# A change to a kernel

A Trainium2 kernel in raw Bass. Each change is traced through the code before it is run; then its result is given, and at the end why.

## The inputs

From the reference program:

~~~python
D_MODEL = 1024
BATCH = 1
SEQ = 1024
DEPTH = 1
DEC_BATCH = 8
DEC_SEQ = 16
PAST_LEN = 128
CHUNK = 64
Q_BLOCK = 128
HEAD_DIM = 64
SB_HEADS = 8
FOX_HEADS = 8
SB_WIDTH = SB_HEADS * HEAD_DIM
FOX_WIDTH = FOX_HEADS * HEAD_DIM
IN_WIDTH = 3 * SB_WIDTH + 3 * FOX_WIDTH + FOX_HEADS
N_GROUPS = 4
EXPERTS_PER_GROUP = 4
N_EXPERTS = N_GROUPS * EXPERTS_PER_GROUP
TOP_K = 2
EXPERT_HIDDEN = 256
N_MOD = 6
RMS_EPS = 1e-6
kernel_name = 'stickbreak_fox_hmoe_stream_step'
_drawn_inputs = setup_inputs
def setup_inputs(seed: int = 0) -> dict:
    key = jax.random.key(seed)
    ks = jax.random.split(key, 32)
    f32 = jnp.float32
    def nrm(k, shape, scale):
        return jax.random.normal(k, shape, f32) * scale
    d = D_MODEL
    return {
        'x_prompt': nrm(ks[0], (BATCH, SEQ, d), 1.0),
        'x_sample': nrm(ks[1], (DEC_BATCH, DEC_SEQ, d), 1.0),
        'cache_sb_k': nrm(ks[2], (DEPTH, DEC_BATCH, SB_HEADS, PAST_LEN, HEAD_DIM), 1.0),
        'cache_sb_v': nrm(ks[3], (DEPTH, DEC_BATCH, SB_HEADS, PAST_LEN, HEAD_DIM), 1.0),
        'cache_fox_k': nrm(ks[4], (DEPTH, DEC_BATCH, FOX_HEADS, PAST_LEN, HEAD_DIM), 1.0),
        'cache_fox_v': nrm(ks[5], (DEPTH, DEC_BATCH, FOX_HEADS, PAST_LEN, HEAD_DIM), 1.0),
        'cache_fox_logf': jax.nn.log_sigmoid(2.0 + nrm(ks[6], (DEPTH, DEC_BATCH, FOX_HEADS, PAST_LEN), 1.0)),
        'c_prompt': nrm(ks[7], (BATCH, d), 1.0),
        'c_sample': nrm(ks[8], (DEC_BATCH, d), 1.0),
        'w_ada': nrm(ks[9], (DEPTH, d, N_MOD * d), d ** -0.5),
        'b_ada': nrm(ks[10], (DEPTH, N_MOD * d), 0.01),
        'g_mix': 1.0 + nrm(ks[11], (DEPTH, d), 0.02),
        'w_in': nrm(ks[12], (DEPTH, d, IN_WIDTH), d ** -0.5),
        'b_f': 2.0 + nrm(ks[13], (DEPTH, FOX_HEADS), 0.1),
        'w_ba': nrm(ks[14], (DEPTH, SB_WIDTH, d), SB_WIDTH ** -0.5),
        'w_bb': nrm(ks[15], (DEPTH, FOX_WIDTH, d), FOX_WIDTH ** -0.5),
        'w_gate': nrm(ks[16], (DEPTH, d, 2 * d), d ** -0.5),
        'b_gate': nrm(ks[17], (DEPTH, 2 * d), 0.01),
        'w_out': nrm(ks[18], (DEPTH, d, d), d ** -0.5),
        'g_moe': 1.0 + nrm(ks[19], (DEPTH, d), 0.02),
        'w_rg': nrm(ks[20], (DEPTH, d, N_GROUPS), d ** -0.5),
        'b_rg': nrm(ks[21], (DEPTH, N_GROUPS), 0.01),
        'w_re': nrm(ks[22], (DEPTH, d, N_EXPERTS), d ** -0.5),
        'b_re': nrm(ks[23], (DEPTH, N_EXPERTS), 0.01),
        'w1': nrm(ks[24], (DEPTH, N_EXPERTS, d, EXPERT_HIDDEN), d ** -0.5),
        'w3': nrm(ks[25], (DEPTH, N_EXPERTS, d, EXPERT_HIDDEN), d ** -0.5),
        'w2': nrm(ks[26], (DEPTH, N_EXPERTS, EXPERT_HIDDEN, d), EXPERT_HIDDEN ** -0.5),
        'g_final': 1.0 + nrm(ks[27], (d,), 0.02),
    }
def setup_inputs(seed=0):
    import zlib
    import numpy as np
    out = dict(_drawn_inputs(seed))
    spreads = {}
    factors = {'b_gate': 22.662,
     'b_rg': 55.438,
     'b_re': 60.634,
     'g_final': 30.141,
     'g_mix': 2.779,
     'cache_fox_logf': 2.843,
     'g_moe': 3.749}
    for name, (base, spread) in spreads.items():
        noise = np.random.default_rng([zlib.crc32(name.encode()), seed]).standard_normal(out[name].shape)
        drawn = base * np.exp(spread * noise) if base else spread * noise
        out[name] = __import__('jax').numpy.asarray(drawn.astype(out[name].dtype))
    for name, factor in factors.items():
        out[name] = (out[name] * factor).astype(out[name].dtype)
    return out
~~~

## The kernel

This version passes the check below. Parts that the changes do not touch are left out, as marked.

~~~python
import concourse.bass as bass
from concourse import mybir
from contextlib import ExitStack
F32 = mybir.dt.float32
F32R = mybir.dt.float32r
BF16 = mybir.dt.bfloat16
I32 = mybir.dt.int32
ACT = mybir.ActivationFunctionType
ALU = mybir.AluOpType
AX = mybir.AxisListType.X
P = 128
D = 1024
KD = D // P
SEQ = 1024
NB, NQ, PAST = 8, 16, 128
T = SEQ + NB * NQ
TT = T // P
# ... lines 18 to 21 left out
PASTS = NB * PAST
SB_Q, SB_K, SB_V = 0, 512, 1024
FX_Q, FX_K, FX_V, FX_F = 1536, 2048, 2560, 3072
# ... lines 25 to 31 stand in the diff
    def __init__(self, sem, base=0):
        self.sem, self.base, self.n = sem, base, 0
    def inc(self, ins):
# ... lines 35 to 41 left out
def program(nc, x_prompt, x_sample, cache_sb_k, cache_sb_v, cache_fox_k, cache_fox_v, cache_fox_logf,
            c_prompt, c_sample, w_ada, b_ada, g_mix, w_in, b_f, w_ba, w_bb, w_gate, b_gate, w_out,
            g_moe, w_rg, b_rg, w_re, b_re, w1, w3, w2, g_final,
            y_prompt, y_sample, sbk_p, sbv_p, fxk_p, fxv_p, lf_p, sbk_s, sbv_s, fxk_s, fxv_s, lf_s):
    scratch = lambda name, shape, dt=F32: nc.dram_tensor(name, shape, dt, kind="Internal").ap()
    ada_d = scratch("ada_d", (6, NB + 1, D))
# ... lines 48 to 53 left out
    x1_d = scratch("x1_d", (T, D))
    h2_d = scratch("h2_d", (T, D))
    moe_d = scratch("moe_d", (T + P, D))
# ... lines 57 to 62 left out
        def sem(name):
            taken.append(nc.alloc_semaphore(f"{stage}_{name}"))
            return taken[-1]
        if stage != "all":
            ctx.callback(give_back)
        sb = lambda name, shape, dt=F32: ctx.enter_context(nc.sbuf_tensor(f"{stage}_{name}", shape, dt))
        return sb, sem
    with top:
        sb, sem = holder(top, "all")
        ident = sb("ident", [P, P])
# ... lines 73 to 77 left out
        G = top.enter_context(nc.psum_tensor("G", [P, 6, 512], F32))
        TB = top.enter_context(nc.psum_tensor("TB", [P, 2, 512], F32))
        def stage_pre(hhi, hlo, wvhi, wvlo, z):
            ctx = ExitStack()
            with ctx:
# ... lines 83 to 172 left out
                def _(pool):
# ... lines 174 to 176 left out
                    step.then_wait(pool, pool.affine_select(out=ident[:], in_=ident[:], compare_op=ALU.not_equal, fill=1.0, base=0,
# ... lines 178 to 181 left out
                def _(pe):
# ... lines 183 to 188 left out
                    pe.transpose(G[:, 5, 0:NV], vrow[:, :], ident[0:NV, 0:NV]).then_inc(vec_turned, 1)
# ... lines 190 to 202 left out
                    def turn_ada(n):
                        pe.wait_ge(ada_row, n + 1)
                        pe.transpose(TB[:, n % 2, P:2 * P], ada[n % 2][:], ident[:]).then_inc(ada_turned, 1)
# ... lines 206 to 383 left out
        def stage_project(hhi, hlo, wvhi, wvlo, z, first_q, first_in, last_gate, last_out, rows, cached, h_plain):
            ctx = ExitStack()
            with ctx:
                sb, sem = holder(ctx, "proj")
                right = lambda name, shape, dt=F32: ctx.enter_context(nc.sbuf_tensor(f"proj_{name}", shape, dt, side="right"))
                KH, TH = KD // 2, T // 2
                HC = TH // 2
                RAWS, RING, AHEAD = 3, 4, 3
                def block_of(name, **side):
                    with nc.sbuf_tensor(f"proj_{name}", [P, 2, KH, TH], F32, **side) as plain:
# ... lines 394 to 431 left out
                STEPS = [(p, m) for p in range(NP) for m in range(7)]
                NS = len(STEPS)
                part = lambda b, j, t: b[:, j * KH:(j + 1) * KH, t * TH:(t + 1) * TH]
# ... lines 435 to 449 left out
                def ready_before(s, i, half):
                    adds = copies = 0
                    first = s - STEPS[s][1]
# ... lines 453 to 461 left out
                SIGMOIDS = [(0, 1, 4), (1, 0, 5), (1, 1, 6), (0, 0, 7)]
# ... lines 463 to 469 left out
                def row(p, i):
                    return last_gate[:] if p == NP - 1 and i == 0 else rows[:, 2 * (p % 2) + i, :]
# ... lines 472 to 679 left out
                def _(act):
# ... lines 681 to 722 left out
                    def sigmoid(p, n):
                        i, half, step = SIGMOIDS[n]
# ... lines 725 to 759 left out
                def _(dve):
# ... lines 761 to 783 left out
                    def forget():
# ... lines 785 to 791 left out
                        for b in range(NB):
                            lo, new = SEQ + b * PAST, SEQ + PASTS + b * NQ
# ... lines 794 to 799 left out
                    def low_wide(c):
                        dve.wait_ge(wide_hi, c + 1)
                        flat = lambda b: b[:, 2 * c:2 * c + 2, :].rearrange("p k n -> p (k n)")
# ... lines 803 to 867 left out
        def stage_items(yhi, ylo, first_q, first_in, last_out, early, ada_raw):
            ctx = ExitStack()
            with ctx:
# ... lines 871 to 875 left out
                ks = [first_q[:, 1, :], sb("ks1", [P, T])[:]]
# ... lines 877 to 900 left out
                A_UNITS = [(r, half) for r in (2, 3, 4) for half in both]
# ... lines 902 to 974 left out
                def _(sp):
# ... lines 976 to 980 left out
                    def load_past(pr):
                        f, u, j = pr // PAIRS, pr % PAIRS, pr % 2
                        sp.dma_start(kc[j][:], kc_d[pr]).then_inc(kc_in[j], 16)
                        new = qk_d[8 * f + u, :, SEQ:T].rearrange("p (b i) -> p b i", i=NQ)
# ... lines 985 to 996 left out
                    def load_f(pr):
                        u, j = pr % PAIRS, pr % 2
                        for e in both:
                            h, row = 2 * u + e, fb[j][:, e, :]
# ... lines 1001 to 1013 left out
                    def load_a(n):
                        r, half = A_UNITS[n]
# ... lines 1016 to 1018 left out
                    def store_a(n):
                        r, half = A_UNITS[n]
                        sp.wait_ge(a_ready, n + 1)
                        for j in range(4):
                            col = half * 512 + j * P
# ... lines 1024 to 1070 left out
                def _(pe):
# ... lines 1072 to 1130 left out
                    def values(n):
# ... lines 1132 to 1157 left out
                        else:
                            for e in both:
                                pe.matmul(G[side_of[e], 4 + y % 2, 0:P], vt[j][:, TT - 1, side_of[e]], w[:, 2 + e, :], start=True, stop=False)
                            for b in range(NB):
                                new = slice(b * NQ, (b + 1) * NQ)
# ... lines 1163 to 1245 left out
                def _(dve):
# ... lines 1247 to 1297 left out
                    def modulate(n):
                        r, half = A_UNITS[n]
                        rows = slice(0, 3 * LO + NR)
                        row = a_row(n)[rows]
# ... lines 1302 to 1326 left out
        def stage_merge(yhi, ylo, mhi, mlo, oraw, early, q_place, owhi, owlo):
            ctx = ExitStack()
            with ctx:
# ... lines 1330 to 1336 left out
                sg = [q_place[:, j, :] for j in range(3)] + [sb("sg3", [P, T])[:]]
# ... lines 1338 to 1349 left out
                def _(sp):
# ... lines 1351 to 1354 left out
                    def load_gate(n):
                        if n >= 4:
                            sp.wait_ge(mix_lo, n // 2 - 1)
                        sp.dma_start(sg[n % 4][:], gate_d[n % 2 * KD + n // 2]).then_inc(sg_in[n % 4], 16)
# ... lines 1359 to 1395 left out
                def _(act):
                    def high(n):
# ... lines 1398 to 1400 left out
                        act.activation(whi[n % 4], wraw[n % 4], ACT.Copy).then_inc(w_hi, 1)
                    def split_out(chunks):
                        for c in chunks:
                            act.activation(owhi[:, 2 * c:2 * c + 2, 0:512], oraw[c][:], ACT.Copy).then_inc(o_hi, 1)
                    def high_mix(i):
                        act.wait_ge(mix_ready, i + 1)
                        act.activation(mhi[:, i, :], sg[2 * i % 4][:], ACT.Copy).then_inc(mix_hi, 1)
# ... lines 1408 to 1415 left out
                    for c in range(NC):
# ... lines 1417 to 1421 left out
                        act.activation(third(mhi[:, KD - 1], c), third(sg[(NU - 2) % 4], c), ACT.Copy).then_inc(third_hi, 1)
                    split_out(range(1, SPLIT))
                @block.vector
                def _(dve):
# ... lines 1426 to 1430 left out
                    def gate(n):
# ... lines 1432 to 1434 left out
                        dve.tensor_tensor(wide(sg[n % 4]), G[:, g:g + 3, 0:CH], wide(sg[n % 4]), ALU.mult).then_inc(m_ready, 1)
                    def low_mix(i):
                        dve.wait_ge(mix_hi, i + 1)
                        dve.tensor_tensor(mlo[:, i, :], sg[2 * i % 4][:], mhi[:, i, :].bitcast(F32), ALU.subtract).then_inc(mix_lo, 1)
# ... lines 1439 to 1446 left out
                    a, b = sg[(NU - 2) % 4], sg[(NU - 1) % 4]
# ... lines 1448 to 1463 left out
        class Values:
            def __init__(self, eng, table, top, first=None):
                self.eng, self.table, self.top, self.first, self.seen = eng, table, top, first, {}
            def __getitem__(self, n):
                if n == 0 and self.first is not None:
                    return self.first
                if n not in self.seen:
                    self.seen[n] = self.eng.value_load(self.table[0:1, n:n + 1], min_val=0, max_val=self.top)
# ... lines 1472 to 1481 stand in the diff
                    sp.dma_start(self.g2[1][i * NQ:(i + 1) * NQ, :], ada_d[5, i + 1:i + 2, :].to_broadcast([NQ, D])).then_inc(self.g2_in, 16)
                elif i == NB:
# ... lines 1484 to 1516 stand in the diff
        def stage_tail(mhi, mlo, gate_w, gate_b, gate_row, raw, tile_expert, tile_side, token, dest, share, whi, wlo, staged, first):
            ctx = ExitStack()
            with ctx:
# ... lines 1520 to 1530 left out
                x1 = [sb(f"x1{j}", [P, D]) for j in range(3)]
# ... lines 1532 to 1584 left out
                wv = w_out[0].rearrange("(k p) n -> p k n", p=P)
                NCH, SPLIT, LOW_SPLIT = 8, 2, 1
                NR = NB + 1
                rows_of = {r: (mod[:, r - 2, :], raw[r - 2][:].rearrange("p k n -> p (k n)")) for r in (2, 3, 4)}
                def chunk(b, c):
                    return b[:, 2 * (c % 4):2 * (c % 4) + 2, c // 4 * 512:(c // 4 + 1) * 512]
                def raw_chunk(c):
# ... lines 1592 to 1598 stand in the diff
                    return G[LO * j:LO * j + NR, 2, 0:256]
                @block.sync
                def _(sp):
                    def load_w(c):
                        sp.dma_start(raw_chunk(c), chunk(wv, c)).then_inc(w_in_[c % 4], 16)
                    def load_x(t):
# ... lines 1605 to 1607 left out
                        sp.dma_start(x1[t % 3][:], src).then_inc(x_in[t % 3], 16)
                    def load_mod(r, s):
# ... lines 1610 to 1612 left out
                        else:
                            if r - 2 >= LOW_SPLIT:
                                sp.wait_ge(w_lo, r - 1 - LOW_SPLIT)
                            for b in range(NB):
# ... lines 1617 to 1636 left out
                    for t in range(TT):
# ... lines 1638 to 1640 left out
                        sp.dma_start(x1_d[t * P:(t + 1) * P, :], x1[t % 3][:]).then_inc(x1_out[t % 3], 16)
# ... lines 1642 to 1653 left out
                    expert, side = Values(sp, tile_expert, NE - 1), Values(sp, tile_side, 1, 0)
# ... lines 1655 to 1662 left out
                def _(pool):
# ... lines 1664 to 1687 left out
                    part = Count(w_step)
                    pool.wait_ge(weights_known, 2)
                    part.then_wait(pool, pool.tensor_copy(wp[:, 0, :], flat_w))
                    part.then_wait(pool, pool.tensor_tensor(w_rest[:, 0, :], flat_w, wp[:, 0, :], ALU.subtract))
                    part.then_wait(pool, pool.tensor_copy(wp[:, 1, :], w_rest[:, 0, :]))
                    part.then_wait(pool, pool.tensor_tensor(w_rest[:, 1, :], w_rest[:, 0, :], wp[:, 1, :], ALU.subtract))
# ... lines 1694 to 1700 left out
                def _(pe):
                    def out(t, halves=(0, 1)):
                        for half in halves:
                            if t >= 2:
                                pe.wait_ge(gated, t - 1)
                            for k in range(KD):
                                if t < 2 and k % 2 == 0 and 4 * half + k // 2 >= LOW_SPLIT:
                                    pe.wait_ge(w_lo, 4 * half + k // 2 + 1 - LOW_SPLIT)
# ... lines 1709 to 1737 left out
                    def logit(t):
# ... lines 1739 to 1741 left out
                        pe.matmul(TB[:, 0, t * 32:t * 32 + NG + NE], strips[t % 2][:], pick[:, 0:NG + NE], start=True, stop=True).then_inc(logits, 1)
# ... lines 1743 to 1782 left out
                    pe.matmul(TB[:, 1, 256:256 + TT * NE], ones[:], M[:].rearrange("p t e -> p e t"), start=True, stop=True).then_inc(prefix, 1)
# ... lines 1784 to 1796 left out
                def _(act):
                    def high(c):
                        if c >= 4:
                            act.wait_ge(w_in_[c % 4], 16)
                        act.activation(chunk(whi, c), raw_chunk(c), ACT.Copy).then_inc(w_hi, 1)
                    def root(t):
                        act.wait_ge(x1_ready, t + 1)
                        act.activation(h2[t % 2][:], x1[t % 3][:], ACT.Square, accum_out=ss[:, t:t + 1]).then_inc(squared, 1)
                        act.wait_ge(squared, t + 1)
                        act.activation(ss[:, t:t + 1], ss[:, t:t + 1], ACT.Sqrt, bias=eps[:, 0:1], scale=1.0 / D).then_inc(rooted, 1)
                    def last_root():
# ... lines 1808 to 1813 left out
                        act.activation(h2[t % 2][:, 512:D], x1[t % 3][:, 512:D], ACT.Square, accum_out=ss[:, t:t + 1]).then_inc(squared, 1)
# ... lines 1815 to 1817 left out
                    def take(t):
# ... lines 1819 to 1821 left out
                        act.activation(h2T[t % 2][:], G[:, 4:6, :].rearrange("p c (k n) -> p (c k) n", n=P), ACT.Copy).then_inc(h2T_ready, 1)
                    def take_strip(t):
# ... lines 1824 to 1826 left out
                        act.activation(strips[t % 2][:], TB[:, 1, t % 2 * P:(t % 2 + 1) * P], ACT.Copy).then_inc(strip_taken, 1)
# ... lines 1828 to 1845 left out
                    for j in range(4):
                        act.activation(gate_row[LO * j:LO * j + NR, 0:256], gate_strip(j), ACT.Copy).then_inc(gate_taken, 1)
                    act.wait_ge(consts, 13)
                    act.wait_ge(tile_onehot, 1)
                    act.activation(to[:, :, 2, :], to[:, :, 0, :], ACT.Copy, scale=row_id[:, 0:1]).then_inc(row_onehot, 1)
                    for i in range(4):
                        if i % 2 == 0:
                            act.wait_ge(first.u_in[0][i // 2], 32)
                        act.activation(first_quarter(first.uhi, i), first_raw(i), ACT.Copy).then_inc(first.u_hi, 1)
                @block.vector
                def _(dve):
# ... lines 1857 to 1873 left out
                    def last_residual():
                        t = TT - 1
                        h, x = h2[t % 2], x1[t % 3]
                        dve.wait_ge(mod_in[2, 1], 16 * NB)
# ... lines 1878 to 1886 left out
                    def last_norm():
                        t = TT - 1
                        dve.wait_ge(mod_in[4, 1], 16 * NB)
                        dve.wait_ge(mod_in[3, 1], 16 * NB)
# ... lines 1891 to 1903 left out
                    def norm(t):
# ... lines 1905 to 1909 left out
                        dve.scalar_tensor_tensor(h2[t % 2][:], x1[t % 3][:], ss[:, t:t + 1], rows_of[4][0], ALU.mult, ALU.mult).then_inc(scaled, 1)
                    dve.tensor_reduce(pick[:], ident[:].rearrange("p (j n) -> p n j", n=LO), AX, ALU.add).then_inc(pick_ready, 1)
# ... lines 1912 to 1947 left out
                    flat = lambda X: X[:].rearrange("p t g j -> p t (g j)")
                    dve.tensor_tensor(M[:], flat(X1), flat(X2), ALU.add).then_inc(m_ready, 1)
# ... lines 1950 to 1978 left out
                    do(dve.tensor_tensor(DD[:], TB[:, 1, 0:TT * NE].rearrange("p (t e) -> p t e", e=NE), total[:].rearrange("p e t -> p t e"), ALU.add))
                    do(dve.scalar_tensor_tensor(DD[:], cnt[:].unsqueeze(1).to_broadcast([P, TT, NE]), float(P), DD[:], ALU.mult, ALU.add))
                    for c, X in enumerate((X1, X2)):
                        do(dve.tensor_tensor(flat(X), flat(X), DD[:], ALU.mult))
                        do(dve.tensor_reduce(sl[:, c, :], flat(X), AX, ALU.add))
# ... lines 1984 to 2001 left out
                    col = lambda bank, c: TB[:, bank, c * SLOT_TILES:(c + 1) * SLOT_TILES]
                    step.inc(dve.tensor_copy(te[:], col(0, 2)))
                    do(dve.tensor_scalar(te2[:], col(0, 0), spare[:, 1:2], spare[:, 0:1], ALU.mult, ALU.add))
                    dve.scalar_tensor_tensor(token, col(0, 1), float(P), te[:], ALU.mult, ALU.add).then_inc(token_ready, 1)
                    do(dve.tensor_tensor(te2[:], te2[:], te[:], ALU.add))
                    step.inc(dve.scalar_tensor_tensor(dest, col(0, 1), float(P), te2[:], ALU.mult, ALU.add))
                    dve.wait_ge(shared, 1)
                    do(dve.tensor_copy(share, col(1, 2)))
                    do(dve.tensor_tensor(share, col(1, 1), share, ALU.add))
                    do(dve.tensor_tensor(share, col(1, 0), share, ALU.add))
                    for i in range(2):
                        dve.wait_ge(first.u_hi, i + 1)
                        dve.tensor_tensor(first_quarter(first.ulo, i), first_raw(i), first_quarter(first.uhi, i).bitcast(F32),
                                          ALU.subtract).then_inc(first.u_lo, 1)
        def stage_experts(tile_expert, tile_side, tok, dest, share, first, last):
            ctx = ExitStack()
            with ctx:
                sb, sem = holder(ctx, "experts", first.taken)
# ... lines 2020 to 2025 stand in the diff
                sb("first_place", [P, 2, KD, 2 * EH])
                uhi = [first.uhi, uhi1]
                ulo = [first.ulo, sb("ulo1", [P, KD, 2 * EH], F32R)]
                dhi = [sb("dhi0", [P, 2, D], F32R), dhi1]
                dlo = [sb(f"dlo{j}", [P, 2, D], F32R) for j in range(2)]
# ... lines 2031 to 2037 stand in the diff
                y_out = sem("ey_out")
                u_hi, u_lo = first.u_hi, first.u_lo
                names = ("g_turned", "g_hi", "g_lo", "d_hi", "d_lo", "up_done", "sg_ready", "gated", "a_ready",
# ... lines 2041 to 2056 stand in the diff
                turned_g = G[:, 0:2, :]
                def up(n):
                    return G[:, 2 + n % 2, :]
                def summed(t):
                    return places[t % 4] if t < SUMS else by_half(x1[t])
# ... lines 2062 to 2068 stand in the diff
                    side = Values(sp, tile_side, 1, 0)
                    def other(n):
                        return experts[n] != experts[n - 1]
                    def load_up(n, c):
                        sp.wait_ge(u_lo, splits(n - 2, c))
                        first.load_up(sp, n, c, experts[n], side[n], other(n))
                    def load_down(n):
                        sp.wait_ge(d_lo, n - 1)
                        first.load_down(sp, n, experts[n], side[n], other(n))
                    def load_x1(t):
                        sp.dma_start(x1[t], x1_d[t * P:(t + 1) * P, :]).then_inc(x1_in[t], 16)
                    first.load_up(sp, 1, 0, experts[1], side[1], other(1))
                    first.load_up(sp, 1, 1, experts[1], side[1], other(1))
                    first.load_down(sp, 1, experts[1], side[1], other(1))
                    load_up(2, 0)
                    load_up(2, 1)
                    for n in range(NT + 2):
                        if 1 <= n < NT - 1:
                            load_down(n + 1)
                        if n + 3 < NT:
                            load_up(n + 3, 0)
                            load_up(n + 3, 1)
                        if n >= 16:
# ... lines 2092 to 2101 stand in the diff
                    sp.wait_ge(y_out, 16 * NT)
                    for t in range(TT):
                        sp.dma_start(y[t], moe_d[t * P:(t + 1) * P, :]).then_inc(y_in[t], 16)
                    for t in range(TT):
                        sp.wait_ge(o_ready, t + 1)
                        dst = y_prompt[0, t * P:(t + 1) * P, :] if t < TT - 1 else y_sample.rearrange("b i n -> (b i) n")
                        sp.dma_start(dst, x1[t]).then_inc(o_out, 16)
                    sp.wait_ge(o_out, 16 * TT)
                @block.gpsimd
                def _(pool):
                    def gather(n):
                        if n >= 4:
                            pool.wait_ge(g_turned, n - 3)
                        first.gather(pool, n, tok, h2_d)
                    def add_rows(n):
                        pool.wait_ge(y_act, n + 1)
# ... lines 2118 to 2124 stand in the diff
                    for n in range(NT + 2):
                        if n + 4 < NT:
                            gather(n + 4)
                        if n >= 2:
                            add_rows(n - 2)
                    pool.wait_ge(y_out, 16 * NT)
                @block.tensor
                def _(pe):
                    def turn_rows(n):
                        pe.wait_ge(hg_in[n % 4], 16 * (n // 4 + 1))
# ... lines 2135 to 2141 stand in the diff
                        pe.wait_ge(g_lo, n + 1)
                        if n >= 2:
                            pe.wait_ge(a_ready, n - 1)
                        for k in range(KD):
                            if n == 0 and k % QK == 0:
                                pe.wait_ge(u_lo, k // QK + 1)
                            elif k % HK == 0:
                                pe.wait_ge(u_lo, splits(n, k // HK))
                            for q, (a, w) in enumerate(((ghi, uhi), (ghi, ulo), (glo, uhi))):
                                m = pe.matmul(up(n), a[j][:, k, :], w[j][:, k, :], start=k == 0 and q == 0, stop=k == KD - 1 and q == 2)
                        m.then_inc(up_done, 1)
                    def turn_act(n):
                        pe.wait_ge(a_ready, n + 1)
# ... lines 2155 to 2161 stand in the diff
                        pe.wait_ge(a_lo, n + 1)
                        pe.wait_ge(d_lo, n + 1)
                        if n:
                            pe.wait_ge(y_act, n)
                            pe.wait_ge(y_dve, n)
                        for c in range(2):
                            for k in range(2):
                                for q, (a, w) in enumerate(((ahi, dhi), (ahi, dlo), (alo, dhi))):
# ... lines 2170 to 2172 left out
                    def place_x1(t):
                        if t == 0:
                            pe.wait_ge(g_lo, NT)
                        elif t == 1:
                            pe.wait_ge(a_ready, NT)
                        elif t == 2:
                            pe.wait_ge(y_act, NT)
                            pe.wait_ge(y_dve, NT)
                        elif t == 3:
                            pe.wait_ge(a_lo, NT)
# ... lines 2183 to 2188 stand in the diff
                        pe.wait_ge(weighed, t + 1)
                        for c in range(2):
                            m = pe.matmul(places[t % 4][:, c, :], ident[:], by_half(y[t])[:, c, :], start=False, stop=True)
                        m.then_inc(x2_pe, 1)
                    turn_rows(0)
                    for n in range(NT + 1):
                        if n < NT:
                            mm_up(n)
                        if n + 1 < NT:
# ... lines 2198 to 2200 left out
                        if n < NT:
# ... lines 2202 to 2209 left out
                def _(act):
                    def high_up(n, c):
                        j = n % 2
                        if n >= 2:
# ... lines 2214 to 2220 stand in the diff
                            act.wait_ge(up_done, n - 1)
                        act.activation(ghi[n % 2][:].rearrange("p (c k) n -> p c (k n)", c=2), turned_g, ACT.Copy).then_inc(g_hi, 1)
                    def gate(n):
# ... lines 2224 to 2226 left out
                        act.activation(sg[n % 2][:], up(n)[:, 0:EH], ACT.Sigmoid).then_inc(sg_ready, 1)
                    def high_down(n):
# ... lines 2229 to 2231 left out
                        act.activation(dhi[n % 2][:], raw_down(side[n]), ACT.Copy).then_inc(d_hi, 1)
                    def high_act(n):
                        act.wait_ge(a_turned, n + 1)
                        if n >= 2:
                            act.wait_ge(down_done, 2 * (n - 1))
# ... lines 2237 to 2245 stand in the diff
                        if 1 <= n <= NT:
                            high_act(n - 1)
                        if n >= 2:
                            take(n - 2)
                        if n + 1 < NT:
                            high_up(n + 1, 0)
                        if n < NT:
                            gate(n)
                        if n + 1 < NT:
                            high_rows(n + 1)
                            high_up(n + 1, 1)
                        if n < NT:
                            high_down(n)
                    act.wait_ge(up_done, NT)
                    for t in range(TT):
# ... lines 2261 to 2264 left out
                        act.activation(by_half(sqd), summed(t), ACT.Square, accum_out=ss[:, t:t + 1]).then_inc(squared, 1)
                        act.wait_ge(squared, t + 1)
                        act.activation(ss[:, t:t + 1], ss[:, t:t + 1], ACT.Sqrt, bias=eps[:, 0:1], scale=1.0 / D).then_inc(rooted, 1)
                @block.vector
                def _(dve):
                    def low_up(n, c):
# ... lines 2271 to 2277 stand in the diff
                        dve.tensor_tensor(glo[n % 2][:].rearrange("p (c k) n -> p c (k n)", c=2), turned_g,
                                          ghi[n % 2][:].bitcast(F32).rearrange("p (c k) n -> p c (k n)", c=2), ALU.subtract).then_inc(g_lo, 1)
                    def gate(n):
                        s = sg[n % 2]
                        dve.wait_ge(sg_ready, n + 1)
                        dve.tensor_tensor(s[:], up(n)[:, 0:EH], s[:], ALU.mult).then_inc(gated, 1)
                        dve.wait_ge(gated, n + 1)
                        dve.scalar_tensor_tensor(s[:], up(n)[:, EH:2 * EH], share[:, n:n + 1], s[:], ALU.mult, ALU.mult).then_inc(a_ready, 1)
# ... lines 2286 to 2289 left out
                    def low_act(n):
                        j = n % 2
                        dve.wait_ge(a_hi, n + 1)
                        dve.tensor_tensor(alo[j][:].rearrange("p k n -> p (k n)"), TB[:, j, 0:EH],
# ... lines 2294 to 2302 stand in the diff
                    for n in range(NT + 2):
                        if 1 <= n <= NT:
                            low_act(n - 1)
                        if n >= 2:
                            take(n - 2)
                        if 1 <= n <= NT:
                            low_down(n - 1)
                        if n + 1 < NT:
                            low_up(n + 1, 0)
                        if n < NT:
                            gate(n)
                        if n + 1 < NT:
                            low_rows(n + 1)
                            low_up(n + 1, 1)
                    def total(t):
                        if t == 0:
                            dve.wait_ge(last.g2_in, 16 * (1 + NB))
                        dve.wait_ge(y_in[t], 16)
                        dve.tensor_tensor(y[t], y[t], g2[t // (TT - 1)][:], ALU.mult).then_inc(weighed, 1)
                        if t >= SUMS:
                            dve.wait_ge(x1_in[t], 16)
                            dve.wait_ge(weighed, t + 1)
                            dve.tensor_tensor(x1[t], x1[t], y[t], ALU.add).then_inc(x2_dve, 1)
                    def norm(t):
                        if t == 0:
                            dve.wait_ge(last.gf_in, 16)
                        dve.wait_ge(rooted, t + 1)
# ... lines 2330 to 2336 stand in the diff
                        if t >= LAG:
                            norm(t - LAG)
        mixed = ExitStack()
# ... lines 2340 to 2342 left out
        with nc.sbuf_tensor("last_gate", [P, T], F32, side="right") as last_gate, nc.sbuf_tensor("rows", [P, 4, T], F32, side="right") as rows, \
                nc.sbuf_tensor("cached", [P, 2, PASTS], F32, side="right") as cached:
            pass
        with nc.sbuf_tensor("y_place", [P, 2, KD, T], F32R, side="right"), nc.sbuf_tensor("first_q", [P, 3, T], F32, side="right") as first_q, \
# ... lines 2347 to 2357 left out
        token, dest = (slots[:, j * SLOT_TILES:(j + 1) * SLOT_TILES].bitcast(I32) for j in range(2))
        share = slots[:, 2 * SLOT_TILES:3 * SLOT_TILES]
        with nc.sbuf_tensor("yhi", [P, KD, T], F32R, side="right") as yhi, nc.sbuf_tensor("ylo", [P, KD, T], F32R, side="right") as ylo, \
                nc.sbuf_tensor("q_place", [P, 3, T], F32, side="right") as q_place, \
# ... lines 2362 to 2367 left out
            with nc.sbuf_tensor("spent", [P, (KD + 2) * D], F32) as spent:
                gate_w, gate_b, gate_row = spent[:, 0:KD * D].rearrange("p (k n) -> p k n", n=D), spent[0:1, KD * D:(KD + 1) * D], spent[:, (KD + 1) * D:]
                with nc.sbuf_tensor("first_uhi", [P, KD, 2 * EH], F32R) as first_uhi, nc.sbuf_tensor("first_ulo", [P, KD, 2 * EH], F32R) as first_ulo:
# ... lines 2371 to 2374 left out
        with nc.sbuf_tensor("plain", [P, 2, KD, D], F32, side="right") as plain:
            first = First(plain, first_uhi, first_ulo)
            with mixed:
                stage_tail(mhi, mlo, gate_w, gate_b, gate_row, oraw, tile_expert, tile_side, token, dest, share, whi, wlo, plain[:, 1], first)
            last = Last()
# ... lines 2380 to 2400 left out
~~~

## The check

Each version is built for the chip and then run in the instruction-level simulator with its race detector on. The run must end, and the outputs must be finite and agree with the reference within bounds. A version can fail by a data race, a semaphore race, a deadlock, NaN or inf, wrong values, a read of memory that it has not written, or a refusal by the build. The simulator fills memory that was never written with NaN and refuses most reads of bytes that still belong to an earlier tile.

## Change 1, to the kernel above

~~~diff
--- before.py
+++ after.py
@@ -25,7 +25,7 @@
 NG, EG, NE, EH = 4, 4, 16, 256
 SLOT_TILES = 33
 MASKED = -1.0e30
-EARLY = 1
+YO = 3
 LO = 32
 EPS = 1e-6
 class Count:
@@ -1472,10 +1472,8 @@
                 return self.seen[n]
         class Last:
             def __init__(self):
-                self.x1 = [sb(f"x1_{j}", [P, D]) for j in range(EARLY)]
                 self.g2 = [sb(f"g2_{j}", [P, D]) for j in range(2)]
                 self.gf = sb("gf", [P, D])
-                self.x1_in = [sem(f"last_x1_in{j}") for j in range(EARLY)]
                 self.g2_in, self.gf_in = sem("last_g2_in"), sem("last_gf_in")
             def load(self, sp, i):
                 if i < NB:
@@ -1484,33 +1482,30 @@
                     sp.dma_start(self.g2[0][:], ada_d[5, 0:1, :].to_broadcast([P, D])).then_inc(self.g2_in, 16)
                 elif i == NB + 1:
                     sp.dma_start(self.gf[:], g_final.rearrange("(a n) -> a n", a=1).to_broadcast([P, D])).then_inc(self.gf_in, 16)
-                elif i < NB + 2 + EARLY:
-                    t = i - NB - 2
-                    sp.dma_start(self.x1[t][:], x1_d[t * P:(t + 1) * P, :]).then_inc(self.x1_in[t], 16)
         class First:
             def __init__(self, plain, uhi, ulo):
                 self.uhi, self.ulo = uhi, ulo
                 flat = plain[:].rearrange("p a k n -> p (a k n)")
-                self.ur = flat[:, 0:2 * KD * 2 * EH].rearrange("p (s k n) -> p s k n", s=2, n=2 * EH)
+                self.ur = flat[:, 0:2 * KD * 2 * EH].rearrange("p (s w k n) -> p s w k n", s=2, w=2, n=EH)
                 self.dr = flat[:, 8 * D:12 * D].rearrange("p (s k n) -> p s k n", s=2, n=D)
                 self.hg = [flat[:, (12 + j) * D:(13 + j) * D] for j in range(4)]
                 self.row = lambda r: flat[:, r * D:(r + 1) * D]
                 self.taken = [nc.alloc_semaphore(f"first_{n}") for n in ("u00", "u01", "u10", "u11", "d0", "d1", "g0", "g1", "g2", "g3", "u_hi", "u_lo")]
                 self.u_in, self.d_in, self.hg_in = (self.taken[0:2], self.taken[2:4]), self.taken[4:6], self.taken[6:10]
                 self.u_hi, self.u_lo = self.taken[10:12]
-                self.w1v, self.w3v = (w[0].rearrange("e (k p) n -> p e k n", p=P) for w in (w1, w3))
-                self.w2v = w2[0].rearrange("e (k p) n -> p e k n", p=P)
+                self.w1v, self.w3v = (w[0].rearrange("e (p k) n -> p e k n", p=P) for w in (w1, w3))
+                self.w2v = w2[0].rearrange("e (p k) n -> p e k n", p=P)
             def gather(self, pool, n, tok, h2_d):
                 pool.indirect_dma_start(self.hg[n % 4], None, h2_d, bass.IndirectOffsetOnAxis(ap=tok[:, n:n + 1], axis=0)).then_inc(self.hg_in[n % 4], 16)
             def raw_up(self, side, c):
-                return self.ur[:, bass.ds(side, 1), c * (KD // 2):(c + 1) * (KD // 2), :].rearrange("p a k n -> p (a k) n")
+                return self.ur[:, bass.ds(side, 1), :, c * (KD // 2):(c + 1) * (KD // 2), :].rearrange("p a w k n -> p a k w n")[:, 0]
             def raw_down(self, side):
                 return self.dr[:, bass.ds(side, 1)].rearrange("p a k n -> p (a k) n")
             def load_up(self, sp, n, c, expert, side, new):
                 ks = slice(c * (KD // 2), (c + 1) * (KD // 2))
-                for col, wv in ((0, self.w1v), (EH, self.w3v)):
-                    sp.dma_start(self.ur[:, bass.ds(side, 1), ks, col:col + EH].rearrange("p a k n -> p (a k) n"),
-                                 wv[:, bass.ds(expert, 1), ks].rearrange("p a k n -> p (a k) n"), cond=new).then_inc(self.u_in[n % 2][c], 16)
+                for w, wv in enumerate((self.w1v, self.w3v)):
+                    sp.dma_start(self.ur[:, bass.ds(side, 1), w, ks].rearrange("p a k n -> p (a k n)"),
+                                 wv[:, bass.ds(expert, 1), ks].rearrange("p a k n -> p (a k n)"), cond=new).then_inc(self.u_in[n % 2][c], 16)
             def load_down(self, sp, n, expert, side, new):
                 sp.dma_start(self.raw_down(side), self.w2v[:, bass.ds(expert, 1)].rearrange("p a k n -> p (a k) n"), cond=new)\
                   .then_inc(self.d_in[n % 2], 16)
@@ -1592,7 +1587,7 @@
                     return raw[c][:] if c < 4 else chunk(staged, c)
                 def first_quarter(b, i):
                     ks = slice(i * (KD // 4), (i + 1) * (KD // 4))
-                    return b[:, ks, :]
+                    return b[:, ks, :].rearrange("p k (w n) -> p k w n", w=2)
                 def first_raw(i):
                     return first.raw_up(0, i // 2)[:, i % 2 * (KD // 4):(i % 2 + 1) * (KD // 4)]
                 def gate_strip(j):
@@ -2020,6 +2015,7 @@
                 NT = SLOT_TILES
                 HK = KD // 2
                 hg, u_in, d_in, raw_up, raw_down = first.hg, first.u_in, first.d_in, first.raw_up, first.raw_down
+                yo = [sb("yo0", [P, D])]
                 ghi = [sb(f"ghi{j}", [P, KD, P], F32R) for j in range(2)]
                 glo = [sb(f"glo{j}", [P, KD, P], F32R) for j in range(2)]
                 uhi1, dhi1 = sb("uhi1", [P, KD, 2 * EH], F32R), sb("dhi1", [P, 2, D], F32R)
@@ -2031,7 +2027,7 @@
                 sg = [sb(f"esg{j}", [P, EH]) for j in range(2)]
                 ahi = [sb(f"ahi{j}", [P, 2, P], F32R) for j in range(2)]
                 alo = [sb(f"alo{j}", [P, 2, P], F32R) for j in range(2)]
-                yo = [sb(f"yo{j}", [P, D]) for j in range(2)]
+                yo += [sb(f"yo{j}", [P, D]) for j in range(1, YO)]
                 hg_in = first.hg_in
                 QK = KD // 4
                 splits = lambda n, c: 2 * n + c + 1 + (2 if n else c + 1)
@@ -2041,16 +2037,16 @@
                          "a_turned", "a_hi", "a_lo", "down_done", "y_act", "y_dve")
                 (g_turned, g_hi, g_lo, d_hi, d_lo, up_done, sg_ready, gated, a_ready,
                  a_turned, a_hi, a_lo, down_done, y_act, y_dve) = [sem("e_" + n) for n in names]
-                spare_rows = [first.row(r) for r in range(16)] + [yo[(NT - 1) % 2][:]]
-                x1 = [b[:] for b in last.x1] + [first.row(r) for r in (13, 14, 15, 12, 0, 1, 2, 3)]
+                spare_rows = [first.row(r) for r in range(16)] + [yo[(NT - 1) % YO][:]]
+                x1 = [first.row(r) for r in (13, 14, 15, 12, 0, 1, 2, 3)] + [yo[(NT - 3) % YO][:]]
                 y = spare_rows[4:12] + spare_rows[16:]
                 SUMS = 7
                 places = [G[:, 0:2, :], G[:, 2:4, :], G[:, 4:6, :], TB[:, 0:2, :]]
                 by_half = lambda b: b.rearrange("p (c n) -> p c n", c=2)
-                sqd, g2, gf = yo[(NT - 2) % 2][:], last.g2, last.gf
+                sqd, g2, gf = yo[(NT - 2) % YO][:], last.g2, last.gf
                 ss = sb("ss", [P, TT])
                 y_in = [sem(f"y_in{t}") for t in range(TT)]
-                x1_in = last.x1_in + [sem(f"x1_in{t}") for t in range(EARLY, TT)]
+                x1_in = [sem(f"x1_in{t}") for t in range(TT)]
                 weighed, x2_pe, x2_dve, squared, rooted, inverted, o_ready, o_out = (
                     sem("weighed"), sem("x2_pe"), sem("x2_dve"), sem("squared"), sem("rooted"), sem("inverted"), sem("o_ready"), sem("o_out"))
                 block = ctx.enter_context(nc.Block())
@@ -2062,7 +2058,7 @@
                 def pieces(n):
                     return [slice(0, QK), slice(QK, HK)] if n == 0 else [slice(0, HK)]
                 def half(b, c):
-                    return b[:, c * HK:(c + 1) * HK, :]
+                    return b[:, c * HK:(c + 1) * HK, :].rearrange("p k (w n) -> p k w n", w=2)
                 @block.sync
                 def _(sp):
                     experts = Values(sp, tile_expert, NE - 1)
@@ -2092,10 +2088,12 @@
                             last.load(sp, n - 16)
                         if NT - 4 <= n < NT:
                             sp.wait_ge(g_turned, n + 1)
-                            load_x1(EARLY + n - (NT - 4))
+                            load_x1(n - (NT - 4))
                     sp.wait_ge(u_lo, splits(NT - 1, 1))
-                    for t in range(EARLY + 4, TT):
+                    for t in range(4, TT - 1):
                         load_x1(t)
+                    sp.wait_ge(y_out, 16 * (NT - 2))
+                    load_x1(TT - 1)
                     sp.wait_ge(d_lo, NT)
                     sp.wait_ge(g_turned, NT)
                     sp.wait_ge(up_done, NT)
@@ -2118,7 +2116,7 @@
                         pool.wait_ge(y_dve, n + 1)
                         if n:
                             pool.wait_ge(y_out, 16 * n)
-                        pool.indirect_dma_start(moe_d, bass.IndirectOffsetOnAxis(ap=dest[:, n:n + 1], axis=0), yo[n % 2][:], None,
+                        pool.indirect_dma_start(moe_d, bass.IndirectOffsetOnAxis(ap=dest[:, n:n + 1], axis=0), yo[n % YO][:], None,
                                                 compute_op=ALU.add).then_inc(y_out, 16)
                     for n in range(1, 4):
                         gather(n)
@@ -2135,7 +2133,7 @@
                         if n:
                             pe.wait_ge(g_lo, n)
                         for k in range(KD):
-                            m = pe.transpose(G[:, k // 4, (k % 4) * P:(k % 4 + 1) * P], hg[n % 4][:, k * P:(k + 1) * P], ident[:])
+                            m = pe.transpose(G[:, k // 4, (k % 4) * P:(k % 4 + 1) * P], hg[n % 4][:, k::KD], ident[:])
                         m.then_inc(g_turned, 1)
                     def mm_up(n):
                         j = n % 2
@@ -2155,7 +2153,7 @@
                         if n >= 2:
                             pe.wait_ge(a_lo, n - 1)
                         for k in range(2):
-                            m = pe.transpose(TB[:, n % 2, k * P:(k + 1) * P], sg[n % 2][:, k * P:(k + 1) * P], ident[:])
+                            m = pe.transpose(TB[:, n % 2, k * P:(k + 1) * P], sg[n % 2][:, k::2], ident[:])
                         m.then_inc(a_turned, 1)
                     def mm_down(n):
                         j = n % 2
@@ -2183,6 +2181,9 @@
                         else:
                             pe.wait_ge(o_ready, t - 3)
                         pe.wait_ge(x1_in[t], 16)
+                        for _ in range(4 if t == 2 else 0):
+                            for c in range(2):
+                                pe.matmul(places[t % 4][:, c, :], ident[:], by_half(x1[t])[:, c, :], start=True, stop=True)
                         for c in range(2):
                             pe.matmul(places[t % 4][:, c, :], ident[:], by_half(x1[t])[:, c, :], start=True, stop=False)
                     def add_y(t):
@@ -2214,7 +2215,7 @@
                             act.wait_ge(up_done, n - 1)
                         act.wait_ge(u_in[j][c], 32 * (n // 2 + 1))
                         for part in pieces(n):
-                            act.activation(half(uhi[j], c)[:, part, :], raw_up(side[n], c)[:, part, :], ACT.Copy).then_inc(u_hi, 1)
+                            act.activation(half(uhi[j], c)[:, part], raw_up(side[n], c)[:, part], ACT.Copy).then_inc(u_hi, 1)
                     def high_rows(n):
                         act.wait_ge(g_turned, n + 1)
                         if n >= 2:
@@ -2237,9 +2238,9 @@
                         act.activation(ahi[n % 2][:].rearrange("p k n -> p (k n)"), TB[:, n % 2, 0:EH], ACT.Copy).then_inc(a_hi, 1)
                     def take(n):
                         act.wait_ge(down_done, 2 * n + 1)
-                        if n >= 2:
-                            act.wait_ge(y_out, 16 * (n - 1))
-                        act.activation(yo[n % 2][:, 0:512], G[:, 4, :], ACT.Copy).then_inc(y_act, 1)
+                        if n >= YO:
+                            act.wait_ge(y_out, 16 * (n - YO + 1))
+                        act.activation(yo[n % YO][:, 0:512], G[:, 4, :], ACT.Copy).then_inc(y_act, 1)
                     side = Values(act, tile_side, 1, 0)
                     high_rows(0)
                     for n in range(NT + 2):
@@ -2271,7 +2272,7 @@
                         j = n % 2
                         for i, part in enumerate(pieces(n)):
                             dve.wait_ge(u_hi, splits(n, c) - len(pieces(n)) + i + 1)
-                            dve.tensor_tensor(half(ulo[j], c)[:, part, :], raw_up(side[n], c)[:, part, :], half(uhi[j], c)[:, part, :].bitcast(F32),
+                            dve.tensor_tensor(half(ulo[j], c)[:, part], raw_up(side[n], c)[:, part], half(uhi[j], c)[:, part].bitcast(F32),
                                               ALU.subtract).then_inc(u_lo, 1)
                     def low_rows(n):
                         dve.wait_ge(g_hi, n + 1)
@@ -2294,9 +2295,9 @@
                                           ahi[j][:].bitcast(F32).rearrange("p k n -> p (k n)"), ALU.subtract).then_inc(a_lo, 1)
                     def take(n):
                         dve.wait_ge(down_done, 2 * n + 2)
-                        if n >= 2:
-                            dve.wait_ge(y_out, 16 * (n - 1))
-                        dve.tensor_copy(yo[n % 2][:, 512:1024], G[:, 5, :]).then_inc(y_dve, 1)
+                        if n >= YO:
+                            dve.wait_ge(y_out, 16 * (n - YO + 1))
+                        dve.tensor_copy(yo[n % YO][:, 512:1024], G[:, 5, :]).then_inc(y_dve, 1)
                     side = Values(dve, tile_side, 1, 0)
                     low_up(0, 1)
                     low_rows(0)
@@ -2330,7 +2331,7 @@
                         dve.reciprocal(ss[:, t:t + 1], ss[:, t:t + 1]).then_inc(inverted, 1)
                         dve.wait_ge(inverted, t + 1)
                         dve.scalar_tensor_tensor(by_half(x1[t]), summed(t), ss[:, t:t + 1], by_half(gf[:]), ALU.mult, ALU.mult).then_inc(o_ready, 1)
-                    LAG = 2
+                    LAG = 3
                     for t in range(TT + LAG):
                         if t < TT:
                             total(t)
~~~

### Trace

1. Hunks in order.
- `EARLY` becomes `YO = 3`.
- `Last` loses one [P, D] buffer, its semaphore and its load.
- `First` turns `ur` from (s k 2EH) into (s w k EH), and the weight views from `(k p)` into `(p k)`. `raw_up` and `load_up` follow.
- `first_quarter` and `half` gain a split into w and n.
- `yo0` is allocated before `ghi`, and `yo1`, `yo2` at the old place.
- `x1`, `y`, `sqd` and `x1_in` are re-indexed.
- The SP loads of x1 are renumbered, with a new wait on `y_out`.
- Scatter and both `take` functions use `% YO`.
- Transposes read `k::KD` and `k::2`.
- `place_x1(2)` gains eight matmuls on G banks 4 and 5.
- The low and high parts of the up weights drop the last index. `LAG` goes from 2 to 3.

2. Are the contraction orders consistent? `"e (p k) n -> p e k n"` puts row 8p+k of w1 and w3 at partition p, chunk k. `hg[n % 4][:, k::KD]` takes columns k, k+8, ..., k+1016, which is 128 columns. After the transpose partition p of chunk k holds feature 8p+k. The matmul pairs `a[j][:, k, :]` with `w[j][:, k, :]`, so both sides hold 8p+k. For w2, row 2p+k sits at [p, k], and `sg[n % 2][:, k::2]` gives hidden column 2p+k, 128 of them. The sum over all k is only permuted. The router's view of h2 is separate (`h2T`) and does not use these views.

3. Is the column order of the up result kept? `raw_up` gives [P, 4, 2, 256] as p, k, w, n, with w=0 from w1 and w=1 from w3. `half` views `uhi` as p k (w n), so w1 lands in columns 0..255 and w3 in 256..511. `gate` applies Sigmoid to `up(n)[:, 0:EH]` and multiplies by `up(n)[:, EH:2 * EH]`: same meaning. In the tail, `first_raw(i)` slices k of that view to [P, 2, 2, 256], and `first_quarter` has the same shape. Each operand has three free dimensions, and the Trainium skill's page on DVE operands describes `tensor_tensor` as taking three 3-D patterns. The partition count is carried separately, so [k, w, n] fits. ACT writes the same shapes.

4. Do the DMA sizes and bounds hold? One side is 2·8·256 = 4096 floats, four rows, as before. Load (c, w) writes 4·256 = 1024 contiguous floats from a contiguous 1024-float source. The joined dimension `a` has count 1, and k and n are contiguous on both sides. Two DMAs still add 32 to `u_in[n % 2][c]`, which matches the wait of `32 * (n // 2 + 1)`.

5. Can a load of half c hit a read of the other half? `load_up(n, c)` waits for `splits(n - 2, c)` and writes k of half c in both w planes. A read of the other half touches k of 1-c in both planes: byte-disjoint, though the spans interleave. The old layout also interleaved column halves from two unordered DMAs, so spans overlapping without shared bytes existed already; the exact bytes are disjoint here.

6. Does the removed early buffer move `first_place`, which stands over the live `first_uhi` and `first_ulo`? Before: x1_0, g2_0, g2_1, gf (16384 bytes), then ghi. After: g2_0, g2_1, gf, then `yo0` (4096 bytes each, 16384 bytes), then ghi. The start of ghi and thus of `first_place` is unchanged. Later, two yo buffers stand where two stood. Total is unchanged, and the semaphore count too: one removed from `Last`, one added in the x1_in list.

7. Is `yo` rotation ordered? `take(3)` waits `y_out` ≥ 16, so scatter 0, which read yo[0], is complete. `take(17)` waits 16·15, covering scatter 14 on slot 2. `take(32)` waits 16·30, covering scatter 29 on slot 2. `add_rows(n)` first waits `16 * n`, so only one scatter is in flight and no increments mix on `y_out`. The scatter of n reads `yo[n % YO]` after `y_act` and `y_dve` reach n+1.

8. Which bytes do the end buffers take? x1[0..3] are rows 13, 14, 15, 12. At n = 29 SP waits `g_turned` ≥ 30 and loads row 13 = hg[1], whose last gather is tile 29; n = 30, 31, 32 give rows 14, 15, 12 the same way. x1[4..7] are rows 0..3, loaded after u_lo 68, the last value. x1[8] is yo[30 % 3] = yo[0]; `sp.wait_ge(y_out, 16 * (NT - 2))` is 496, meaning scatters 0..30 are done, and no later tile uses slot 0. y[8] is yo[32 % 3] = yo[2], loaded after 16·33. sqd is yo[31 % 3] = yo[1]. Its first write is the Square of tile 0, which needs the sum with y[0], hence `weighed`, `y_in[0]` and all scatters; the exact wait in lines 2261 to 2264 is left out. y rows 4..11 meet none of x1's rows. All nine entries of each list exist.

9. Can the new waits deadlock? SP's wait for 496 comes after all weight loads and the g2 and gf loads, so nothing the scatters need is behind it. `place_x1(0)` waits `g_lo` 33 and x1_in[0], which needs only g_turned 30 and earlier SP loads. x1_in[3] needs g_turned 33 and `load_down(32)`, which waits d_lo 31, independent of `mm_down(32)`. x1_in[4..7] are issued before the new wait. The call places of `place_x1` are in omitted lines, but its own waits already demand later progress than the new loads do.

10. Are the eight new matmuls ordered? They follow the y_act 33 and y_dve 33 waits that free banks 4 and 5, and `x1_in[2]`. Each has start and stop true, one 512-column bank each. The next matmul has `start=True`, which the PSUM page of the Trainium skill says clears the bits and overwrites, so x1 is counted once. The repeated values are finite and nobody reads between, since `x2_pe` comes only from `add_y`.

11. Does `LAG = 3` stall? DVE runs total 0..3 before norm(0). `total(t)` waits only y_in, x1_in, its own `weighed`, and g2; none depends on PE or on o_ready. `place_x1(4)` waits o_ready 1, which norm(0) gives after total(3). norm(8) runs at t = 11, within `TT + LAG` = 12. norm(t) still waits rooted t+1, so places[t % 4] is read by ACT before DVE, and PE rewrites it only after o_ready.

12. Are dropped names still used? `last.load` with i ≥ 10 falls through harmlessly. No printed line uses `last.x1` or `EARLY`. Omitted lines cannot be checked.

13. Weighing: no printed line yields a fault. The riskiest new access is the load of x1[8] into yo[0], closed by the wait for 16·31 together with the serial scatters. The permuted weight rows match the strided transposes, and the address of the live first weights is preserved. The forecast is a pass.

Verdict before the run: it passes the check (chance of passing: 88 in 100).

### Result

The version passed the check.

## Why change 1 passed

A near version read memory that it had not written, or went out of bounds:

~~~text
RuntimeError: Attempt to read data for sbuf tensor first_ulo (id: 104) accessed memory that's potentially conflicting with
  - experts_ulo1 (line 68, 
~~~

From that version to this one:

~~~diff
--- before.py
+++ after.py
@@ -2016,4 +2016,5 @@
                 HK = KD // 2
                 hg, u_in, d_in, raw_up, raw_down = first.hg, first.u_in, first.d_in, first.raw_up, first.raw_down
+                yo = [sb("yo0", [P, D])]
                 ghi = [sb(f"ghi{j}", [P, KD, P], F32R) for j in range(2)]
                 glo = [sb(f"glo{j}", [P, KD, P], F32R) for j in range(2)]
@@ -2027,5 +2028,5 @@
                 ahi = [sb(f"ahi{j}", [P, 2, P], F32R) for j in range(2)]
                 alo = [sb(f"alo{j}", [P, 2, P], F32R) for j in range(2)]
-                yo = [sb(f"yo{j}", [P, D]) for j in range(YO)]
+                yo += [sb(f"yo{j}", [P, D]) for j in range(1, YO)]
                 hg_in = first.hg_in
                 QK = KD // 4
~~~

The easy place to break is the stack of SBUF addresses. `first_uhi` and `first_ulo` stay live from the tail into the expert stage, covered only by the placeholder `sb("first_place", [P, 2, KD, 2 * EH])`, which is 32768 bytes per partition: 16384 for each buffer. Its start depends on everything allocated before it.

Before the change, `x1_0`, `g2_0`, `g2_1` and `gf` stood ahead of `ghi`: 4 × 4096 = 16384 bytes. The change removes `x1_0`, leaving 12288. The line `yo = [sb("yo0", [P, D])]` puts 4096 bytes back before `ghi`, so the placeholder keeps its address.

The near version allocated all three `yo` buffers after the placeholder. Every buffer from `ghi` through `alo1`, the placeholder included, then stood 4096 bytes lower, and `ulo1`, the next buffer after `first_place`, covered the last 4096 bytes of `first_ulo`. The message names exactly that pair, `first_ulo` and `experts_ulo1`. The deciding rule, that most reads of an older tensor's bytes are refused while a newer tensor's writes stand in them, comes from the message and the stated check.

On a chip. No chip run of this version is shown, and a pass in the simulator leaves that open.

The trace in hindsight. The forecast was right. Step 6 decided it: it found 16384 bytes ahead of `ghi` both before and after, and the near version's failure confirms that this was the live risk, although step 13 ranked the load of `x1[8]` as riskiest. Step 11 is false in "none depends on PE": the loads behind `y_in` are issued after `sp.wait_ge(up_done, NT)`, a TensorE count; that is earlier work, so no cycle follows. The `LAG` verdict stands. Step 3 inferred that [k, w, n] fits the operand format; the build accepted it. Steps 8, 9 and 12 left omitted lines open: the wait before the first Square, the places where `place_x1` is called, and uses of dropped names. The pass settles these for the build and simulator only.

To carry over. When a change removes or moves an allocation ahead of a placeholder that guards still-live buffers at fixed addresses, add up the bytes allocated before the placeholder in both versions and require them to match.
